# A change to a kernel

A Trainium2 kernel in Tile for eight cores. Each change is traced through the code before it is run; then its result is given, and at the end why.

## The inputs

From the reference program:

~~~python
D_MODEL = 1024
BATCH = 1
SEQ = 512
DEPTH = 1
DEC_BATCH = 1
DEC_SEQ = 1024
PAST_LEN = 128
GRID_W = 64
HEAD_DIM = 64
A_HEADS = 8
A_KV_HEADS = 2
A_GROUP = A_HEADS // A_KV_HEADS
B_HEADS = 8
NA_ROWS_MAX = 8
NA_COLS = 16
Q_BLOCK = 128
D_FF = 4 * D_MODEL
ROPE_THETA = 10000.0
ALPHA = (2 * DEPTH) ** 0.25
BETA = (8 * DEPTH) ** -0.25
EPS = 1e-6
A_Q = A_HEADS * HEAD_DIM
A_KV = A_KV_HEADS * HEAD_DIM
B_W = B_HEADS * HEAD_DIM
N_IN = A_Q + 2 * A_KV + 3 * B_W + 2 * D_MODEL
SPLIT_POINTS = [A_Q, A_Q + A_KV, A_Q + 2 * A_KV, A_Q + 2 * A_KV + B_W,
                A_Q + 2 * A_KV + 2 * B_W, A_Q + 2 * A_KV + 3 * B_W,
                A_Q + 2 * A_KV + 3 * B_W + D_MODEL]
RPB_R = 2 * NA_ROWS_MAX - 1
RPB_C = 2 * NA_COLS - 1
kernel_name = "hybrid_gqa_natten_deepnorm_encoder"
_drawn_inputs = setup_float32
def setup_float32(seed: int = 0) -> dict:
    key = jax.random.key(0)
    ks = jax.random.split(key, 20)
    f32 = jnp.float32
    nrm = lambda k, shape, s: jax.random.normal(k, shape, f32) * s
    return {
        "x_prompt": nrm(ks[0], (BATCH, SEQ, D_MODEL), 1.0),
        "x_sample": nrm(ks[1], (DEC_BATCH, DEC_SEQ, D_MODEL), 1.0),
        "c_prompt": nrm(ks[2], (BATCH, D_MODEL), 1.0),
        "c_sample": nrm(ks[3], (DEC_BATCH, D_MODEL), 1.0),
        "w_ada": nrm(ks[4], (DEPTH, D_MODEL, 6 * D_MODEL), 0.5 * D_MODEL ** -0.5),
        "b_ada": nrm(ks[5], (DEPTH, 6 * D_MODEL), 0.02),
        "w_in": nrm(ks[6], (DEPTH, D_MODEL, N_IN), D_MODEL ** -0.5),
        "q_norm_a": 1.0 + nrm(ks[7], (DEPTH, HEAD_DIM), 0.05),
        "k_norm_a": 1.0 + nrm(ks[8], (DEPTH, HEAD_DIM), 0.05),
        "rpb_b": nrm(ks[9], (DEPTH, B_HEADS, RPB_R, RPB_C), 0.1),
        "w_out_a": nrm(ks[10], (DEPTH, A_Q, D_MODEL), A_Q ** -0.5),
        "w_out_b": nrm(ks[11], (DEPTH, B_W, D_MODEL), B_W ** -0.5),
        "w_out": nrm(ks[12], (DEPTH, D_MODEL, D_MODEL), BETA * D_MODEL ** -0.5),
        "ln_mix_g": 1.0 + nrm(ks[13], (DEPTH, D_MODEL), 0.05),
        "ln_mix_b": nrm(ks[14], (DEPTH, D_MODEL), 0.02),
        "w_ff1": nrm(ks[15], (DEPTH, D_MODEL, D_FF), D_MODEL ** -0.5),
        "w_ff2": nrm(ks[16], (DEPTH, D_FF, D_MODEL), BETA * D_FF ** -0.5),
        "ln_ff_g": 1.0 + nrm(ks[17], (DEPTH, D_MODEL), 0.05),
        "ln_ff_b": nrm(ks[18], (DEPTH, D_MODEL), 0.02),
    }
def setup_float32(seed=0):
    import zlib
    import numpy as np
    out = dict(_drawn_inputs(seed))
    spreads = {}
    factors = {'q_norm_a': 8.0, 'k_norm_a': 8.0, 'rpb_b': 8.0, 'ln_mix_b': 2.807, 'ln_ff_b': 2.909}
    for name, (base, spread) in spreads.items():
        noise = np.random.default_rng([zlib.crc32(name.encode()), seed]).standard_normal(out[name].shape)
        drawn = base * np.exp(spread * noise) if base else spread * noise
        out[name] = __import__('jax').numpy.asarray(drawn.astype(out[name].dtype))
    for name, factor in factors.items():
        out[name] = (out[name] * factor).astype(out[name].dtype)
    return out
def setup_inputs():
    return {k: jnp.asarray(v).astype(jnp.bfloat16) for k, v in setup_float32(0).items()}
~~~

## The kernel

This version passes the check below.

~~~python
import numpy as np
import ml_dtypes
from concourse import mybir
import concourse.bass as bass
A = mybir.AluOpType
AF = mybir.ActivationFunctionType
AX = mybir.AxisListType.X
BF = mybir.dt.bfloat16
FH = mybir.dt.float16
F32 = mybir.dt.float32
W8 = ("core_a", "core_b", "hbm")
EPS = 1e-6
ALPHA = 2.0 ** 0.25
NEG = -1e30
def input_shard_spec():
    return {
        "x_sample": (None, W8, None),
        "x_prompt": (None, W8, None),
        "w_ada": (None, W8, None),
        "c_prompt": (None, W8),
        "c_sample": (None, W8),
        "rpb_b": (None, W8, None, None),
    }
def _consts():
    c = np.zeros((128, 832), np.float32)
    c[:, 0:128] = np.eye(128)
    for p in range(128):
        c[p, (128 if p < 64 else 704) + p % 64] = 1.0
        c[p, (192 if p < 64 else 768) + (p % 64 ^ 1)] = 1.0
        c[p, 256 + 64 * (p // 64):256 + 64 * (p // 64) + 64] = 1.0 / 64
    c[:, 384:512] = 1.0 / 1024
    for i in range(4):
        for dc in range(31):
            c[32 * i + dc, 512 + 78 + i - dc] = 1.0
    for q in range(64):
        cs = min(max(q - 8, 0), 48)
        m = np.full(64, NEG)
        m[cs:cs + 16] = 0.0
        c[q, 640:704] = m
        c[q + 64, 640:704] = m
    return c.astype(ml_dtypes.bfloat16)
def _rope():
    out = np.zeros((8, 128, 2, 192), np.float16)
    inv = 1.0 / (10000.0 ** (np.arange(16) * 2.0 / 32))
    for r in range(8):
        t = np.concatenate([np.arange(128) + 128 * r, np.arange(64) + 64 * r])
        ang = np.concatenate([(t // 64)[:, None] * inv[None], (t % 64)[:, None] * inv[None]], -1)
        for d in range(64):
            co, si = np.cos(ang[:, d // 2]), np.sin(ang[:, d // 2])
            for h in (0, 64):
                out[r, d + h, 0] = co
                out[r, d + h, 1] = si if d % 2 == 0 else -si
    return out
def kernel(tc, ins, outs):
    nc = tc.nc
    G = [list(range(8))]
    cst_d = nc.inline_tensor(_consts(), name="cst_d")
    rope_d = nc.inline_tensor(_rope(), name="rope_d")
    pid = nc.gpsimd.partition_id()
    V, S, P, T = nc.vector, nc.scalar, nc.gpsimd, nc.tensor
    with tc.sbuf_pool(name="sb", bufs=1) as sb, tc.psum_pool(name="pp", bufs=1) as pp, \
            tc.manual_schedule(engines={mybir.EngineType.SP}):
        def st(shape, dt, name, tag=None, bufs=1):
            return sb.tile(shape, dt, name=name, tag=tag or name, bufs=bufs)
        cnt = [0]
        PB = {"S": 3, "ST": 3, "O": 2}
        def ps(tag):
            cnt[0] += 1
            return pp.tile([128, 512], F32, name=f"ps{cnt[0]}", tag=tag, bufs=PB[tag])
        def mm(out, l, r, start=True, stop=True):
            return T.matmul(out, l, r, start=start, stop=stop, skip_group_check=True)
        rr = [0]
        def evac(out, in_, scale=None, eng=None):
            rr[0] += 1
            e = eng or ("act" if rr[0] % 2 else "dve")
            if e == "act":
                S.activation(out, in_, AF.Copy, scale=1.0 if scale is None else scale)
            elif scale is None:
                V.tensor_copy(out, in_)
            else:
                V.tensor_scalar(out=out, in0=in_, scalar1=float(scale), scalar2=None, op0=A.mult)
        eps = st([128, 1], F32, "eps")
        V.memset(eps[:], EPS)
        S.preload_act_table_set("natural_log_exp_and_others")
        wada1 = st([128, 4096], BF, "wada1", tag="w", bufs=12)
        wada2 = st([128, 4096], BF, "wada2", tag="w", bufs=12)
        cc_ = st([128, 2], BF, "cc_")
        xs = st([128, 1024], BF, "xs")
        xp = st([64, 1024], BF, "xp")
        cst = st([128, 832], BF, "cst")
        rope = st([128, 2, 192], FH, "rope")
        rows = st([50, 128], BF, "rows")
        rows2 = st([32, 128], BF, "rows2")
        rpb = st([16, 31], BF, "rpb")
        nc.sync.dma_start(out=cc_[:, 0:1], in_=ins["c_sample"][0].rearrange("(p o) -> p o", o=1))
        nc.scalar.dma_start(out=cc_[:, 1:2], in_=ins["c_prompt"][0].rearrange("(p o) -> p o", o=1))
        nc.sync.dma_start(out=xs[:], in_=ins["x_sample"][0])
        nc.scalar.dma_start(out=cst[:, 0:128], in_=cst_d[:, 0:128])
        nc.scalar.dma_start(out=wada1[:, 0:2048], in_=ins["w_ada"][0][:, 0:2048])
        nc.sync.dma_start(out=xp[:], in_=ins["x_prompt"][0])
        nc.sync.dma_start(out=rows[0:48], in_=ins["b_ada"][0].rearrange("(a b) -> a b", b=128))
        nc.scalar.dma_start(out=cst[:, 128:832], in_=cst_d[:, 128:832])
        nc.gpsimd.dma_start(out=rpb[0:15], in_=ins["rpb_b"][0, 0])
        nc.gpsimd.dma_start(out=rope[:], in_=rope_d[bass.ds(pid, 1)].rearrange("o p a b -> (o p) a b"))
        for i, nm in enumerate(["q_norm_a", "k_norm_a"]):
            nc.gpsimd.dma_start(out=rows[48 + i:49 + i].rearrange("p (j d) -> p j d", j=2),
                              in_=ins[nm][0:1].unsqueeze(1).to_broadcast([1, 2, 64]))
        ident = cst[:, 0:128]
        ones_d = cst[:, 384:512]
        NB = 12
        wch = {}
        pieces = []
        def wload(key, view, width=4096):
            t = sb.tile([128, 4096], BF, name=f"w_{key}", tag="w", bufs=NB)
            k = view.shape[1]
            n = view.shape[2]
            tv = t[:, 0:k * n].rearrange("p (k n) -> p k n", k=k)
            hk = k // 2
            for a, b in ((0, hk), (hk, k)):
                i = nc.sync.dma_start(out=tv[:, a:b], in_=view[:, a:b])
                if len(pieces) >= 2:
                    tc.add_manual_dep(i.ins, pieces[-2].ins.name,
                                      mybir.DependencyInfo(mybir.DependencyClass.Sync, mybir.DependencyReason.DATA),
                                      reason="")
                pieces.append(i)
            wch[key] = tv
        win_v = ins["w_in"][0].rearrange("(k p) n -> p k n", p=128)
        def load_win(j):
            wload(f"in{j}", win_v[:, :, 512 * j:min(4352, 512 * j + 512)])
        load_win(1)
        in1b = pieces[-1]
        load_win(0)
        load_win(2)
        load_win(3)
        load_win(4)
        load_win(5)
        nc.sync.dma_start(out=wada2[:], in_=ins["w_ada"][0][:, 2048:6144])
        XU = st([128, 2, 8, 192], BF, "XU")
        xT, uT = XU[:, 0], XU[:, 1]
        xa = st([128, 8, 192], BF, "xa")
        pcol = st([128, 50], F32, "pcol")
        gcol = st([128, 32], BF, "gcol")
        gcolf = st([128, 32], F32, "gcolf")
        BB = st([128, 960], BF, "BB")
        BU = st([128, 512], BF, "BU")
        raw = st([64, 15, 64], BF, "raw", tag="nb", bufs=2)
        rq = st([128, 2, 192], FH, "rq")
        rk = st([128, 2, 192], FH, "rk")
        bbv = BB[:].rearrange("p (r c) -> p r c", c=64)
        buv = BU[:].rearrange("p (r c) -> p r c", c=64)
        cf = st([128, 2], F32, "cf")
        ce = st([128, 2], F32, "ce")
        cs = st([128, 2], BF, "cs")
        ms1 = st([128, 32], F32, "ms1")
        md1 = st([128, 8, 32], F32, "md1")
        mod1 = st([128, 16, 2], F32, "mod1")
        rp4 = st([128, 64], BF, "rp4")
        P.memset(rp4[:], 0.0)
        def tr8(src, n, tag="S"):
            t = ps(tag)
            tb = t[:].bitcast(BF)
            for k in range(8):
                T.transpose(tb[:, n * k:n * k + n], src[0:n, 128 * k:128 * k + 128], ident[0:n, 0:n])
            return tb[:, 0:8 * n].rearrange("p (k n) -> p k n", k=8)
        wz = st([128, 512], BF, "wz", tag="npT", bufs=3)
        V.memset(wz[:], 0.0)
        def warm(n):
            t = ps("ST")
            for i in range(n):
                mm(t[:], wz[:, 0:128], wz[:])
        rawx = []
        def startup():
            S.activation(ce[:], cc_[:], AF.Exp, scale=-1.0)
            V.tensor_scalar(out=ce[:], in0=ce[:], scalar1=1.0, scalar2=None, op0=A.add)
            V.reciprocal(out=cf[:], in_=ce[:])
            V.tensor_tensor(out=cs[:], in0=cc_[:], in1=cf[:], op=A.mult)
            warm(10)
            m1 = ps("ST")
            for i in range(16):
                mm(m1[:, 2 * i:2 * i + 2], wada1[:, 128 * i:128 * i + 128], cs[:])
            bs = st([128, 2, 6], F32, "bs")
            mv = st([128, 2], F32, "mv")
            rs_ = st([128, 1], F32, "rs_")
            xhs = st([128, 1024], BF, "xhs")
            xhp = st([64, 1024], BF, "xhp")
            pst = st([64, 4], F32, "pst")
            for j in range(2):
                V.bn_stats(out=bs[:, j], in_=xs[:, 512 * j:512 * j + 512])
            V.bn_aggr(out=mv[:], in_=bs[:].rearrange("p a b -> p (a b)"))
            c1 = V.tensor_copy(ms1[:], m1[:, 0:32])
            tc.add_manual_dep(in1b.ins, c1.ins.name,
                              mybir.DependencyInfo(mybir.DependencyClass.Sync, mybir.DependencyReason.DATA), reason="")
            with tc.collective(replica_groups=G, shared_outs=[md1[:]], sems=1) as cc:
                inc = cc.remote_dma_broadcast_einops(md1[:], ms1[:], remote_sem=cc.sems[0], repeat="R p f -> S p R f")
                cc.wait_inc(cc.sems[0], inc, acquire=[md1[:]])
            S.activation(rs_[:], mv[:, 1:2], AF.Ln, bias=eps[:])
            S.activation(rs_[:], rs_[:], AF.Exp, scale=-0.5)
            S.activation(xhp[:], xp[:], AF.Identity, accum_out=pst[:, 0:1])
            V.tensor_scalar(out=xhs[:], in0=xs[:], scalar1=mv[:, 0:1], scalar2=rs_[:], op0=A.subtract, op1=A.mult)
            V.tensor_scalar(out=pst[:, 0:1], in0=pst[:, 0:1], scalar1=-1.0 / 1024, scalar2=None, op0=A.mult)
            S.activation(xhp[:], xp[:], AF.Square, bias=pst[:, 0:1], accum_out=pst[:, 1:2])
            S.activation(pst[:, 2:3], pst[:, 1:2], AF.Ln, scale=1.0 / 1024, bias=eps[0:64])
            S.activation(pst[:, 2:3], pst[:, 2:3], AF.Exp, scale=-0.5)
            warm(2)
            h = tr8(xhs, 128)
            V.tensor_copy(xT[:, :, 0:128], h)
            pc = ps("O")
            pcb = pc[:].bitcast(BF)
            T.transpose(pcb[:, 0:50], rows[0:50], ident[0:50, 0:50])
            V.tensor_copy(pcol[:], pcb[:, 0:50])
            V.tensor_scalar(out=pcol[:, 8:24], in0=pcol[:, 8:24], scalar1=1.0, scalar2=None, op0=A.add)
            V.tensor_scalar(out=pcol[:, 32:48], in0=pcol[:, 32:48], scalar1=1.0, scalar2=None, op0=A.add)
            V.tensor_scalar(out=xhp[:], in0=xp[:], scalar1=pst[:, 0:1], scalar2=pst[:, 2:3], op0=A.add, op1=A.mult)
            rx = tr8(xs, 128)
            h = tr8(xhp, 64)
            rxp = tr8(xp, 64)
            V.tensor_reduce(out=mod1[:], in_=md1[:].rearrange("p r (t c) -> p t c r", c=2), axis=AX, op=A.add)
            V.tensor_tensor(out=mod1[:], in0=mod1[:], in1=pcol[:, 0:16].unsqueeze(2).to_broadcast([128, 16, 2]), op=A.add)
            t = ps("O")
            T.transpose(t[:].bitcast(BF)[0:31, 0:15], rpb[0:15, 0:31], ident[0:15, 0:15])
            for k in range(8):
                V.tensor_scalar(out=uT[:, k, 0:128], in0=xT[:, k, 0:128], scalar1=mod1[:, 8 + k, 0:1],
                                scalar2=mod1[:, k, 0:1], op0=A.mult, op1=A.add)
                if k == 0:
                    V.tensor_copy(xT[:, :, 128:192], h)
                if k < 5:
                    S.activation(uT[:, k, 128:192], xT[:, k, 128:192], AF.Identity, scale=mod1[:, 8 + k, 1:2],
                                 bias=mod1[:, k, 1:2])
                else:
                    P.tensor_scalar(out=uT[:, k, 128:192], in0=xT[:, k, 128:192], scalar1=mod1[:, 8 + k, 1:2],
                                    scalar2=mod1[:, k, 1:2], op0=A.mult, op1=A.add)
            for i in range(4):
                V.tensor_copy(rp4[32 * i:32 * i + 31, 15 * i:15 * i + 15], t[:].bitcast(BF)[0:31, 0:15])
            rawx.extend((rx, rxp))
            V.tensor_scalar(out=rk[:], in0=rope[:], scalar1=pcol[:, 49:50], scalar2=None, op0=A.mult)
            V.tensor_scalar(out=rq[:], in0=rope[:], scalar1=pcol[:, 48:49], scalar2=0.125, op0=A.mult, op1=A.mult)
        def bias_mm():
            for hf in range(2):
                t = ps("O")
                for c in range(8):
                    c0 = 32 * hf + 4 * c
                    mm(t[0:64, 60 * c:60 * c + 60], cst[:, 512 + 63 - c0:512 + 127 - c0], rp4[:, 0:60])
                S.activation(raw[:, :, 32 * hf:32 * hf + 32], t[0:64, 0:480].rearrange("p (c r) -> p r c", r=15), AF.Copy)
        def bias_tables():
            mk = cst[0:64, 640:704].unsqueeze(1)
            V.tensor_tensor(out=bbv[0:64], in0=raw[:], in1=mk.to_broadcast([64, 15, 64]), op=A.add)
            V.tensor_copy(bbv[64:128, 1:15], bbv[0:64, 0:14])
            V.tensor_copy(buv[0:64], bbv[0:64, 3:11])
            V.tensor_copy(buv[64:128], bbv[0:64, 3:11])
        def gparams():
            pc = ps("O")
            pcb = pc[:].bitcast(BF)
            T.transpose(pcb[:, 0:32], rows2[0:32], ident[0:32, 0:32])
            S.activation(gcol[:], pcb[:, 0:32], AF.Copy)
            S.activation(gcolf[:], pcb[:, 0:32], AF.Copy)
        P.memset(BB[64:128, 0:64], 0.0)
        SQK = st([128, 2, 8, 192], FH, "SQK")
        sQA, sKA = SQK[0:64, 0], SQK[0:64, 1]
        sQB = st([128, 8, 192], BF, "sQB")
        sKB = st([128, 8, 192], BF, "sKB")
        sV = st([128, 8, 192], BF, "sV")
        qa_s = st([128, 1024], FH, "qa_s")
        qa_p = st([128, 512], FH, "qa_p")
        ka_s = st([128, 1024], FH, "ka_s")
        ka_p = st([128, 512], FH, "ka_p")
        for t_, v_ in ((qa_s, 0.0), (qa_p, 0.0), (ka_s, 256.0), (ka_p, 256.0)):
            V.memset(t_[64:128], v_)
        qb_s = st([128, 1024], BF, "qb_s")
        qb_p = st([128, 512], BF, "qb_p")
        kb_s = st([128, 1024], BF, "kb_s")
        kb_p = st([128, 512], BF, "kb_p")
        v_s = st([128, 1024], BF, "v_s", tag="xhp")
        v_p = st([128, 512], BF, "v_p")
        tg = st([128, 16, 192], BF, "tg")
        NM = st([128, 12, 65], FH, "NM")
        V.memset(NM[:], 0.0)
        mxs = st([128, 12, 2], F32, "mxs")
        oSA = st([128, 8, 64], BF, "oSA", tag="md1")
        oSB = st([128, 8, 64], BF, "oSB")
        oPA = st([64, 8, 64], BF, "oPA")
        oPB = st([64, 8, 64], BF, "oPB")
        rec = st([128, 12], F32, "rec")
        nbm = st([128, 12, 4], F32, "nbm")
        nbr = st([128, 12], F32, "nbr")
        VT = st([128, 19, 129], BF, "VT")
        P.memset(VT[:, :, 64:65], 1.0)
        oaP = st([64, 512], BF, "oaP")
        obP = st([64, 512], BF, "obP")
        pcy = [0]
        def proj(i, tag=None, t=None, k0=0, k1=8):
            if t is None:
                pcy[0] += 1
                t = ps(tag or ("ST", "ST", "ST", "S")[pcy[0] % 4])
            ch = wch[f"in{i // 4}"]
            c = (i % 4) * 128
            for k in range(k0, k1):
                mm(t[:, 0:192], ch[:, k, c:c + 128], uT[:, k], start=(k == 0), stop=(k == 7))
            return t
        rst = {}
        def ropeA(i):
            t = proj(i)
            sq = st([128, 192], BF, f"sq{i}", tag="sq", bufs=2)
            S.activation(sq[:], t[:, 0:192], AF.Square)
            rst[i] = [t, sq]
        def ropeB(i):
            t, sq = rst[i]
            r = ps("O")
            mm(r[:, 0:192], cst[:, 256:384], sq[:])
            rl = st([128, 192], F32, f"rl{i}", tag="rl", bufs=2)
            S.activation(rl[:], r[:, 0:192], AF.Ln, bias=eps[:])
            S.activation(rl[:], rl[:], AF.Exp, scale=-0.5)
            qn = st([128, 192], FH, f"qn{i}", tag="qn", bufs=2)
            V.tensor_tensor(out=qn[:], in0=t[:, 0:192], in1=rl[:], op=A.mult)
            ab = st([128, 2, 192], FH, f"ab{i}", tag="ab", bufs=2)
            tab = rk if i == 4 else rq
            V.tensor_tensor(out=ab[:], in0=qn[:].unsqueeze(1).to_broadcast([128, 2, 192]), in1=tab[:], op=A.mult)
            rst[i] = ab
        def ropeC(i):
            ab = rst[i]
            o = [ps("S"), ps("S")]
            for m_, st_ in ((0, True), (1, False)):
                for h in range(2):
                    c_ = (128, 704)[h] + 64 * m_
                    mm(o[h][0:64, 0:192], cst[:, c_:c_ + 64], ab[:, m_], start=st_, stop=not st_)
            for h in range(2):
                if i == 4:
                    evac(sKA[:, 4 * h], o[h][0:64, 0:192], eng="act")
                    V.tensor_copy(sKA[:, 4 * h + 1:4 * h + 4], sKA[:, 4 * h].unsqueeze(1).to_broadcast([64, 3, 192]))
                else:
                    evac(sQA[:, 2 * i + h], o[h][0:64, 0:192], eng=("act", "dve")[h])
        def bproj(j):
            dst, b, scale = (sQB, 6, 0.125) if j < 4 else (sKB, 10, None)
            t = proj(b + j % 4)
            e = ("act", "dve")[j % 2]
            evac(dst[64:128, 2 * (j % 4)], t[0:64, 0:192], scale, eng=e)
            evac(dst[64:128, 2 * (j % 4) + 1], t[64:128, 0:192], scale, eng=e)
        def vproj(j):
            if j == 0:
                t = proj(5)
                for g_ in range(2):
                    evac(sV[0:64, 4 * g_], t[64 * g_:64 * g_ + 64, 0:192], eng="act")
                    V.tensor_copy(sV[0:64, 4 * g_ + 1:4 * g_ + 4], sV[0:64, 4 * g_].unsqueeze(1).to_broadcast([64, 3, 192]))
            else:
                t = proj(13 + j)
                for g_ in range(2):
                    evac(sV[64:128, 2 * (j - 1) + g_], t[64 * g_:64 * g_ + 64, 0:192], eng=("act", "dve")[j % 2])
        def a2a(pairs):
            outs_ = [d for d, _ in pairs]
            with tc.collective(replica_groups=G, shared_outs=outs_, sems=len(pairs)) as cc:
                incs = []
                for i, (d, s_) in enumerate(pairs):
                    incs.append(cc.remote_dma_broadcast_einops(d, s_, remote_sem=cc.sems[i], rearrange="R p S f -> S p R f"))
                for i, (d, s_) in enumerate(pairs):
                    cc.wait_inc(cc.sems[i], incs[i], acquire=[d])
        def r8(ap):
            return ap.rearrange("p (r f) -> p r f", r=8)
        KD = {"p": (qa_p, ka_p, qb_p, kb_p, 4, 8), "s": (qa_s, ka_s, qb_s, kb_s, 8, 0)}
        def gS(kind, t, j):
            q, k, _, _, nkt, b = KD[kind]
            ix = b + t
            s_ = ps("S")
            mm(s_[:], q[:, 128 * t:128 * t + 128], k[:, 512 * j:512 * j + 512])
            V.tensor_reduce(out=mxs[:, ix, j:j + 1], in_=s_[:], axis=AX, op=A.max)
            if kind == "s" and j == 1:
                V.tensor_tensor(out=mxs[:, ix, 0:1], in0=mxs[:, ix, 0:1], in1=mxs[:, ix, 1:2], op=A.max)
            if kind == "p" or j == 1:
                V.tensor_scalar(out=NM[:, ix, 64:65], in0=mxs[:, ix, 0:1], scalar1=-1.0 / 256, scalar2=None, op0=A.mult)
        def gN(kind, h):
            q, b = KD[kind][0], KD[kind][5]
            t = ps("O")
            for j in range(4):
                mm(t[0:65, 128 * j:128 * j + 128], NM[:, b + 4 * h + j], ident)
            S.activation(q[64:65, 512 * h:512 * h + 512], t[64:65, :], AF.Copy)
        pts = {}
        def gT(kind, h, j):
            q, k = KD[kind][0:2]
            if j == 0:
                pts[kind, h] = st([128, 8, 512], BF, f"pt{kind}{h}", tag="pt", bufs=2)
            s_ = ps("ST")
            mm(s_[:], k[:, 128 * j:128 * j + 128], q[:, 512 * h:512 * h + 512])
            S.activation(pts[kind, h][:, j], s_[:], AF.Exp)
        def o_dst(sd, pd, kind, t):
            if kind == "s":
                return [(slice(0, 128), sd[:, t])]
            return [(slice(0, 64), pd[:, 2 * t]), (slice(64, 128), pd[:, 2 * t + 1])]
        gpo = {}
        def gPV(kind, h, t):
            nkt, b = KD[kind][4:6]
            pt = pts[kind, h]
            if t == 0:
                gpo[kind, h] = ps("O")
            o = gpo[kind, h]
            for j in range(nkt):
                mm(o[:, 65 * t:65 * t + 65], pt[:, j, 128 * t:128 * t + 128], VT[:, b + j, 0:65], start=(j == 0), stop=(j == nkt - 1))
            if t == 3:
                ix = b + 4 * h
                ov = o[:, 0:260].rearrange("p (t d) -> p t d", t=4)
                V.reciprocal(out=rec[:, ix:ix + 4], in_=ov[:, :, 64])
                if kind == "s":
                    V.tensor_tensor(out=oSA[:, 4 * h:4 * h + 4], in0=ov[:, :, 0:64],
                                    in1=rec[:, ix:ix + 4].unsqueeze(2).to_broadcast([128, 4, 64]), op=A.mult)
                else:
                    pv = oPA[:].rearrange("p (t o) d -> p o t d", o=2)
                    for o_ in range(2):
                        sl = slice(64 * o_, 64 * o_ + 64)
                        V.tensor_tensor(out=pv[:, o_], in0=ov[sl, :, 0:64],
                                        in1=rec[sl, ix:ix + 4].unsqueeze(2).to_broadcast([64, 4, 64]), op=A.mult)
        def vtrans(n0):
            if n0 < 12:
                src, o0 = (v_s, 0) if n0 < 8 else (v_p, 8)
                t = ps("O")
                tb = t[:].bitcast(BF)
                for j in range(4):
                    c = 128 * (n0 - o0 + j)
                    T.transpose(tb[:, 128 * j:128 * j + 128], src[:, c:c + 128], ident)
                sv = tb[:, 0:512].rearrange("p (j d) -> p j d", j=4)
                S.activation(VT[:, n0:n0 + 4, 0:64], sv[:, :, 0:64], AF.Copy)
                S.activation(VT[:, n0:n0 + 4, 65:129], sv[:, :, 64:128], AF.Copy)
            else:
                t = ps("O")
                tb = t[:].bitcast(BF)
                for j in range(7):
                    T.transpose(tb[:, 128 * j:128 * j + 128], v_s[:, 64 + 128 * j:192 + 128 * j], ident)
                S.activation(VT[:, 12:19, 65:129], tb[:, 0:896].rearrange("p (j d) -> p j d", j=7)[:, :, 64:128], AF.Copy)
        def nprep0():
            V.memset(qb_s[0:64], 0.0)
            V.memset(qb_p[0:64], 0.0)
            V.memset(kb_p[0:64], 0.0)
            V.memset(kb_s[0:64, 960:1024], 0.0)
        def nprep():
            lo = qb_s[0:64].rearrange("p (t h c) -> p t h c", t=8, h=2)[:, 2:6, 1]
            hi = qb_s[64:128].rearrange("p (t h c) -> p t h c", t=8, h=2)[:, 2:6, 1]
            V.tensor_copy(lo, hi)
            V.memset(hi, 0.0)
            V.tensor_copy(kb_s[0:64, 0:960], kb_s[64:128, 64:1024])
        nst = {}
        def win(kind, t):
            r = 2 * t
            rows_ = 16 if kind == "s" else 8
            return r, min(max(r - 4, 0), rows_ - 8), min(max(r - 3, 0), rows_ - 8)
        def nS(kind, t):
            q, k, b = KD[kind][2], KD[kind][3], KD[kind][5]
            ix = b + t
            r, w0, w1 = win(kind, t)
            s_ = ps("S")
            mm(s_[:], q[:, 128 * t:128 * t + 128], k[:, 64 * w0:64 * w0 + 512])
            if w0 == w1:
                off = (w0 - r + 7) * 64
                bias = BB[:, off:off + 512]
            else:
                bias = BU[:]
            sb_ = st([128, 512], F32, f"nb{ix}", tag="nb", bufs=2)
            V.tensor_tensor_reduce(out=sb_[:], in0=s_[:], in1=bias, scale=1.0, scalar=NEG, op0=A.add, op1=A.max,
                                   accum_out=nbm[:, ix, 0:1])
            V.tensor_scalar(out=nbm[:, ix, 1:2], in0=nbm[:, ix, 0:1], scalar1=-1.0, scalar2=None, op0=A.mult)
            nst[ix] = sb_
        def nE(kind, t):
            ix = KD[kind][5] + t
            p_ = st([128, 512], BF, f"np{ix}", tag="np", bufs=4)
            S.activation(p_[:], nst[ix][:], AF.Exp, bias=nbm[:, ix, 1:2], accum_out=nbm[:, ix, 2:3])
            nst[ix] = p_
        def nT(kind, t):
            ix = KD[kind][5] + t
            tp_ = ps("O")
            tb = tp_[:].bitcast(BF)
            for j in range(4):
                T.transpose(tb[:, 128 * j:128 * j + 128], nst[ix][:, 128 * j:128 * j + 128], ident)
            pT = st([128, 512], BF, f"npT{ix}", tag="npT", bufs=3)
            evac(pT[:], tb[:, 0:512], eng=("act", "dve")[t % 2])
            nst[ix] = pT
        def nPV(kind, t):
            ix = KD[kind][5] + t
            o = ps("O")
            diff = win(kind, t)[1] != win(kind, t)[2]
            for u in range(2):
                r, w0, w1 = win(kind, t + u)
                pT = nst[ix + u]
                v0 = 8 if kind == "p" else w0 // 2
                for j in range(4):
                    if diff:
                        mm(o[:, 128 * u:128 * u + 128], pT[:, 128 * j:128 * j + 128], VT[:, v0 + j:v0 + j + 13:12, 65:129],
                           start=(j == 0), stop=(j == 3))
                    else:
                        mm(o[:, 128 * u:128 * u + 64], pT[:, 128 * j:128 * j + 128], VT[:, v0 + j, 65:129],
                           start=(j == 0), stop=(j == 3))
            V.reciprocal(out=nbr[:, ix:ix + 2], in_=nbm[:, ix:ix + 2, 2])
            rb = nbr[:, ix:ix + 2].unsqueeze(2)
            ov = o[:, 0:256].rearrange("p (t w d) -> p t w d", t=2, w=2)
            if kind == "s" and not diff:
                V.tensor_tensor(out=oSB[:, t:t + 2], in0=ov[:, :, 0], in1=rb.to_broadcast([128, 2, 64]), op=A.mult)
            else:
                for o_ in range(2):
                    sl = slice(64 * o_, 64 * o_ + 64)
                    if kind == "s":
                        d = oSB[sl, t:t + 2]
                    else:
                        d = oPB[:, 2 * t:2 * t + 4].rearrange("p (t o) d -> p o t d", o=2)[:, o_]
                    V.tensor_tensor(out=d, in0=ov[sl, :, o_ if diff else 0], in1=rb[sl].to_broadcast([64, 2, 64]), op=A.mult)
        ms2 = st([128, 64], F32, "ms2")
        md2 = st([128, 8, 64], F32, "md2", tag="xhs")
        mod2 = st([128, 32, 2], F32, "mod2")
        def mod2_send():
            m2 = ps("O")
            for i in range(32):
                mm(m2[:, 2 * i:2 * i + 2], wada2[:, 128 * i:128 * i + 128], cs[:])
            V.tensor_copy(ms2[:], m2[:, 0:64])
            with tc.collective(replica_groups=G, shared_outs=[md2[:]], sems=1) as cc:
                inc = cc.remote_dma_broadcast_einops(md2[:], ms2[:], remote_sem=cc.sems[0], repeat="R p f -> S p R f")
                cc.wait_inc(cc.sems[0], inc, acquire=[md2[:]])
        def mod2_recv():
            V.tensor_reduce(out=mod2[:], in_=md2[:].rearrange("p r (t c) -> p t c r", c=2), axis=AX, op=A.add)
            V.tensor_tensor(out=mod2[:], in0=mod2[:], in1=pcol[:, 16:48].unsqueeze(2).to_broadcast([128, 32, 2]), op=A.add)
            V.tensor_scalar(out=mod2[:, 0:8], in0=mod2[:, 0:8], scalar1=0.5, scalar2=None, op0=A.mult)
        gps = {}
        def gate(i, hf):
            if hf == 0:
                gps[i] = proj(18 + i, "ST", None, 0, 4)
            else:
                t = proj(18 + i, None, gps[i], 4, 8)
                S.activation(tg[:, i], t[:, 0:192], AF.Tanh, scale=0.5)
        def kview(w, r0, r1, c0, c1):
            return ins[w][0][r0:r1, c0:c1].rearrange("(k p) n -> p k n", p=128)
        for j in range(6, 9):
            load_win(j)
        for i, nm in enumerate(["ln_mix_g", "ln_mix_b", "ln_ff_g", "ln_ff_b"]):
            nc.sync.dma_start(out=rows2[8 * i:8 + 8 * i], in_=ins[nm][0].rearrange("(a b) -> a b", b=128))
        wload("oa", kview("w_out_a", 0, 512, 0, 1024))
        wload("ob", kview("w_out_b", 0, 512, 0, 1024))
        wload("wo0", kview("w_out", 0, 1024, 0, 512))
        wload("wo1", kview("w_out", 0, 1024, 512, 1024))
        slots = [[] for _ in range(44)]
        def at(i, f, *a):
            slots[i].append((f, a))
        D = [("g", "p", t, 0) for t in range(4)]
        g8 = [("g", "s", t, j) for t in range(8) for j in range(2)]
        n12 = [("n", "p", t) for t in range(4)] + [("n", "s", t) for t in range(8)]
        for h in range(2):
            for i in range(4):
                D += [g8[8 * h + 2 * i], n12[4 * h + i], g8[8 * h + 2 * i + 1]]
        D += n12[8:]
        for i in range(4):
            at(6 + i, gT, "p", 0, i)
        for j in range(8):
            at(18 + j, gT, "s", 0, j)
            at(30 + j, gT, "s", 1, j)
        at(5, gN, "p", 0)
        at(17, gN, "s", 0)
        at(29, gN, "s", 1)
        for i, d in enumerate(D):
            if d[0] == "g":
                at(i, gS, *d[1:])
            else:
                at(i, nS, *d[1:])
                at(i + 1, nE, *d[1:])
                at(max(i + 3, 13 + d[2] // 2 if d[1] == "p" else 0), nT, *d[1:])
                if d[2] % 2:
                    at(max(i + 4, 14 + d[2] // 2 if d[1] == "p" else 0), nPV, d[1], d[2] - 1)
        for i, t in enumerate((8, 0, 4, 12)):
            at(11 + i // 2, vtrans, t)
        for t in range(4):
            at(15, gPV, "p", 0, t)
            at(28, gPV, "s", 0, t)
            at(40, gPV, "s", 1, t)
        at(20, a2a, [(r8(oaP[:]), oPA[:]), (r8(obP[:]), oPB[:])])
        at(22, mod2_send)
        at(3, nprep)
        at(34, mod2_recv)
        at(28, gparams)
        fill = [(vproj, (j,)) for j in range(5)] + [(a2a, ([(r8(v_s[:]), sV[:, :, 0:128]), (r8(v_p[:]), sV[:, :, 128:192])],))]
        fill += [(gate, (i, hf)) for i in (0, 1, 2, 3, 8, 9, 10, 11, 4, 5, 6, 7, 12, 13, 14, 15) for hf in range(2)]
        with tc.manual_schedule(engines={mybir.EngineType.PE, mybir.EngineType.Activation, mybir.EngineType.DVE}):
            startup()
            with nc.named_scope("qkv"):
                ropeA(4)
                bproj(0)
                bproj(1)
                ropeB(4)
                S.activation(xa[:, :, 0:128], rawx[0], AF.Copy, scale=ALPHA)
                S.activation(xa[:, :, 128:192], rawx[1], AF.Copy, scale=ALPHA)
                vproj(0)
                ropeA(0)
                ropeA(1)
                ropeC(4)
                ropeB(0)
                ropeA(2)
                ropeB(1)
                ropeC(0)
                ropeA(3)
                ropeB(2)
                ropeC(1)
                bproj(2)
                ropeB(3)
                ropeC(2)
                bproj(3)
                bproj(4)
                ropeC(3)
                a2a([(r8(ka_s[0:64]), sKA[:, :, 0:128]), (r8(qa_s[0:64]), sQA[:, :, 0:128]),
                     (r8(ka_p[0:64]), sKA[:, :, 128:192]), (r8(qa_p[0:64]), sQA[:, :, 128:192])])
                bias_mm()
                nprep0()
                for j in range(5, 8):
                    bproj(j)
                bias_tables()
                a2a([(r8(qb_s[64:128]), sQB[64:128, :, 0:128]), (r8(kb_s[64:128]), sKB[64:128, :, 0:128]),
                     (r8(qb_p[64:128]), sQB[64:128, :, 128:192]), (r8(kb_p[64:128]), sKB[64:128, :, 128:192])])
                vproj(1)
                vproj(2)
            cyc = [0]
            dtags = ["S", "ST"]
            def dps():
                cyc[0] += 1
                return ps(dtags[cyc[0] % len(dtags)])
            GR = {"p": (128, 64, 1), "s": (0, 128, 0), "s0": (0, 64, 0), "s1": (64, 64, 0)}
            def gsl(grp):
                c0, n, ci = GR[grp]
                return slice(c0, c0 + n), n, ci
            mix = st([128, 8, 192], BF, "mix", tag="sV")
            OTp = st([128, 2, 4, 64], BF, "OTp", tag="sKB")
            def attn_out(grp, oa, ob):
                sl, n, ci = gsl(grp)
                opp, opt, wop = {}, {}, {}
                def ot(i, k):
                    if grp == "p":
                        return OTp[:, i, k]
                    return H_[i][:, 3072 + 128 * k:3200 + 128 * k]
                def tr():
                    for i, o in ((0, oa), (1, ob)):
                        t = dps()
                        tb = t[:].bitcast(BF)
                        for j in range(4):
                            T.transpose(tb[:, n * j:n * j + n], o[0:n, 128 * j:128 * j + 128], ident[0:n, 0:n])
                        d = OTp[:, i].rearrange("p k n -> p (k n)") if grp == "p" else H_[i][:, 3072:3584]
                        evac(d, tb[:, 0:4 * n], eng=("act", "dve")[i])
                def op(g4, i, j0, j1):
                    w = ("oa", "ob")[i]
                    if j0 == 0:
                        opp[i] = dps()
                    for j in range(j0, j1):
                        for k in range(4):
                            mm(opp[i][:, n * j:n * j + n], wch[w][:, k, 128 * (4 * g4 + j):128 * (4 * g4 + j) + 128], ot(i, k),
                               start=(k == 0), stop=(k == 3))
                    if j1 < 4:
                        return
                    tt = st([128, 512], BF, f"t{i}{grp}{g4}", tag=("np", "npT")[i], bufs=(4, 3)[i])
                    opt[i] = tt[:, 0:4 * n].rearrange("p (j n) -> p j n", j=4)
                    V.scalar_tensor_tensor(out=opt[i], in0=tg[:, 8 * i + 4 * g4:8 * i + 4 * g4 + 4, sl], scalar=1.0,
                                           in1=opp[i][:, 0:4 * n].rearrange("p (j n) -> p j n", j=4), op0=A.add, op1=A.mult)
                    if i:
                        V.tensor_tensor(out=mix[:, 4 * g4:4 * g4 + 4, sl], in0=opt[0], in1=opt[1], op=A.add)
                def wo(f, h):
                    if h == 0:
                        wop[f] = dps()
                    t = wop[f]
                    for k in range(4 * h, 4 * h + 4):
                        mm(t[:, 0:n], wch[f"wo{f // 4}"][:, k, 128 * (f % 4):128 * (f % 4) + 128], mix[:, k, sl], start=(k == 0), stop=(k == 7))
                    if h == 0:
                        return
                    V.scalar_tensor_tensor(out=Y1[:, f, 0, sl], in0=t[:, 0:n], scalar=mod2[:, f, ci:ci + 1], in1=xa[:, f, sl], op0=A.mult, op1=A.add)
                    if f % 2:
                        S.activation(Y1[:, f - 1:f + 1, 1, sl], Y1[:, f - 1:f + 1, 0, sl], AF.Square)
                    if f >= 4:
                        stat(grp, Y1, f - 4)
                def ws():
                    for k in range(4, 8):
                        stat(grp, Y1, k)
                ops = [lambda g4=g4, i=i, h=h: op(g4, i, 2 * h, 2 * h + 2) for g4 in range(2) for i in range(2) for h in range(2)]
                order = [(0, 0), (1, 0), (2, 0), (3, 0)]
                for f in range(8):
                    order.append((f, 1))
                    if f < 4:
                        order.append((f + 4, 0))
                return [tr] + ops, [lambda f=f, h=h: wo(f, h) for f, h in order], ws
            fill = fill[3:]
            p_ops, p_wo, p_tail = attn_out("p", oaP, obP)
            fill += [(f, ()) for f in p_ops]
            fi = 0
            for i, sl in enumerate(slots):
                n = 3 if i == 1 else 99 if i == 43 else 0 if i in (2, 5) else 1
                for _ in range(n):
                    if fi < len(fill):
                        f, a_ = fill[fi]
                        fi += 1
                        with nc.named_scope("F_" + f.__name__):
                            f(*a_)
                for f, a_ in sl:
                    with nc.named_scope(f.__name__):
                        f(*a_)
            oaS = st([128, 512], BF, "oaS", tag="qb_p")
            obS = st([128, 512], BF, "obS", tag="kb_p")
            with nc.named_scope("a2aOs"):
                a2a([(r8(oaS[:]), oSA[:]), (r8(obS[:]), oSB[:])])
            S.preload_act_table_set("natural_log_exp_and_others")
            for j in range(8):
                wload(f"f1{j}", kview("w_ff1", 0, 1024, 512 * j, 512 * j + 512))
            for j in range(8):
                wload(f"f2{j}", kview("w_ff2", 512 * j, 512 * j + 512, 0, 1024))
            H_ = [st([128, 4096], BF, f"H{i}", tag="pt", bufs=2) for i in range(2)]
            Hf = H_
            Hk = [h_[:, 0:3072].rearrange("p (k n) -> p k n", k=16) for h_ in Hf]
            Y1 = st([128, 8, 2, 192], BF, "Y1", tag="XU")
            X1 = st([128, 8, 2, 192], BF, "X1", tag="SQK")
            xn = st([128, 8, 192], BF, "xn")
            x1a = st([128, 8, 192], BF, "x1a", tag="sQB")
            u2 = st([128, 8, 192], BF, "u2", tag="sKB")
            m2b = st([128, 16, 2], BF, "m2b")
            def H(i, sl):
                return Hk[i // 16][:, i % 16, sl]
            stp = {}
            def stat(grp, y, k):
                sl, n, ci = gsl(grp)
                if k == 0:
                    stp[grp] = ps("O")
                mm(stp[grp][:, 0:2 * n], ones_d, y[:, k, :, sl], start=(k == 0), stop=(k == 7))
            def bn_(col, n):
                return col.unsqueeze(2).to_broadcast([128, 8, n])
            def ln_steps(grp, y, out, gcols, bcols, gf, bf_):
                sl, n, ci = gsl(grp)
                cnt[0] += 1
                u = cnt[0]
                mu = st([128, 128], BF, f"mu{u}", tag="mu", bufs=2)
                mf = st([128, 128], F32, f"mf{u}", tag="mf", bufs=1)
                va = st([128, 128], F32, f"va{u}", tag="va", bufs=2)
                rb = st([128, 128], BF, f"rb{u}", tag="rb", bufs=2)
                def s1():
                    t, t2 = stp[grp][:, 0:n], stp[grp][:, n:2 * n]
                    S.activation(mf[:, 0:n], t[:, 0:n], AF.Square)
                    V.tensor_copy(mu[:, 0:n], t[:, 0:n])
                    V.tensor_tensor(out=va[:, 0:n], in0=t2[:, 0:n], in1=mf[:, 0:n], op=A.subtract)
                def hv(h):
                    return slice(4 * h, 4 * h + 4)
                def b4(ap):
                    return ap[:, 0:n].unsqueeze(1).to_broadcast([128, 4, n])
                def s2(h):
                    if h == 0:
                        S.activation(va[:, 0:n], va[:, 0:n], AF.Ln, bias=eps[:])
                        S.activation(rb[:, 0:n], va[:, 0:n], AF.Exp, scale=-0.5)
                    V.tensor_tensor(out=xn[:, hv(h), sl], in0=y[:, hv(h), 0, sl], in1=b4(mu), op=A.subtract)
                def s3(h):
                    V.tensor_tensor(out=xn[:, hv(h), sl], in0=xn[:, hv(h), sl], in1=b4(rb), op=A.mult)
                def s4(h):
                    k = 3 + h
                    P.tensor_scalar(out=out[:, k, sl], in0=xn[:, k, sl], scalar1=gf[:, k:k + 1], scalar2=bf_[:, k:k + 1], op0=A.mult, op1=A.add)
                    for k in ((0, 1), (2,))[h]:
                        S.activation(out[:, k, sl], xn[:, k, sl], AF.Identity, scale=gf[:, k:k + 1], bias=bf_[:, k:k + 1])
                    if h == 0:
                        V.tensor_tensor(out=xn[:, 5:8, sl], in0=xn[:, 5:8, sl], in1=gcols[:, 5:8].unsqueeze(2).to_broadcast([128, 3, n]), op=A.mult)
                    else:
                        V.tensor_tensor(out=out[:, 5:8, sl], in0=xn[:, 5:8, sl], in1=bcols[:, 5:8].unsqueeze(2).to_broadcast([128, 3, n]), op=A.add)
                return [s1] + [lambda f=f, h=h: f(h) for f in (s2, s3, s4) for h in range(2)]
            def mid_steps(grp):
                sl, n, ci = gsl(grp)
                a_ = ln_steps(grp, Y1, X1[:, :, 0], gcol[:, 0:8], gcol[:, 8:16], gcolf[:, 0:8], gcolf[:, 8:16])
                def q(h):
                    if h == 0:
                        S.activation(X1[:, 0:4, 1, sl], X1[:, 0:4, 0, sl], AF.Square)
                    else:
                        V.tensor_tensor(out=X1[:, 4:8, 1, sl], in0=X1[:, 4:8, 0, sl], in1=X1[:, 4:8, 0, sl], op=A.mult)
                def m():
                    for k in range(8):
                        stat(grp, X1, k)
                b_ = ln_steps(grp, X1, u2, m2b[:, 8:16, ci], m2b[:, 0:8, ci], mod2[:, 16:24, ci], mod2[:, 8:16, ci])
                def xa1():
                    P.tensor_scalar(out=x1a[:, :, sl], in0=X1[:, :, 0, sl], scalar1=ALPHA, scalar2=None, op0=A.mult)
                return a_ + [lambda: q(0), lambda: q(1)] + [m] + b_ + [xa1]
            def ff1(grp):
                sl, n, ci = gsl(grp)
                gw = 256 // n
                t_ = [None]
                def t1(i):
                    if i % gw == 0:
                        t_[0] = dps()
                    t = t_[0]
                    o = i % gw
                    for k in range(8):
                        mm(t[:, n * o:n * o + n], wch[f"f1{i // 4}"][:, k, 128 * (i % 4):128 * (i % 4) + 128], u2[:, k, sl], start=(k == 0), stop=(k == 7))
                    if o < gw - 1:
                        return
                    rl = st([128, 256], BF, f"rl{grp}{i}", tag="rlu", bufs=3)
                    S.activation(rl[:, 0:gw * n], t[:, 0:gw * n], AF.Relu)
                    rv = rl[:, 0:gw * n].rearrange("p (g n) -> p g n", g=gw)
                    V.tensor_tensor(out=Hk[i // 16][:, i % 16 - gw + 1:i % 16 + 1, sl], in0=rv, in1=rv, op=A.mult)
                return [lambda i=i: t1(i) for i in range(32)]
            zz = st([128, 128], BF, "zz", tag="v_p")
            V.memset(zz[:], 0.0)
            hold = [None]
            def ff2a(f):
                if f == 0:
                    hold[0] = ps("O")
                    mm(hold[0][:], zz[:], wch["f20"][:, 0, 0:512], start=True, stop=False)
                for k in range(16):
                    mm(hold[0][:, 64 * f:64 * f + 64], wch[f"f2{k // 4}"][:, k % 4, 128 * f:128 * f + 128], H(k, gsl("p")[0]),
                       start=False, stop=False)
            def ff2(grp, row0, o_):
                sl, n, ci = gsl(grp)
                gi = ("p", "s0", "s1").index(grp)
                tt = [None]
                st8 = st([64, 8, 6], F32, f"st8{grp}", tag="st8", bufs=1)
                mv = st([64, 4], F32, f"fmv{grp}", tag="fmv", bufs=2)
                def tr(f):
                    if f == 0:
                        tt[0] = ps("ST")[:].bitcast(BF)
                    T.transpose(tt[0][:, 128 * f:128 * f + 128], Y2[:, gi, f], ident)
                    V.bn_stats(out=st8[:, f], in_=tt[0][0:64, 128 * f:128 * f + 128])
                def t1(f):
                    if grp == "p":
                        t, k0 = hold[0][:, 64 * f:64 * f + 64], 16
                    else:
                        t, k0 = dps(), 0
                    for k in range(k0, 32):
                        mm(t[:, 0:n], wch[f"f2{k // 4}"][:, k % 4, 128 * f:128 * f + 128], H(k, sl), start=(k == k0 and k0 == 0), stop=(k == 31))
                    V.scalar_tensor_tensor(out=Y2[:, gi, f, 0:64], in0=t[:, 0:n], scalar=mod2[:, 24 + f, ci:ci + 1], in1=x1a[:, f, sl], op0=A.mult, op1=A.add)
                    if f:
                        tr(f - 1)
                yc = st([64, 1024], BF, f"yc{grp}", tag="qa_s")
                ysb = st([64, 1024], BF, f"ysb{grp}", tag="nb", bufs=2)
                C = [slice(0, 512), slice(512, 1024)]
                def f0():
                    tr(7)
                    V.bn_aggr(out=mv[:, 0:2], in_=st8[:].rearrange("p a b -> p (a b)"))
                    S.activation(mv[:, 2:3], mv[:, 1:2], AF.Ln, bias=eps[0:64])
                    S.activation(mv[:, 2:3], mv[:, 2:3], AF.Exp, scale=-0.5)
                    f1(0)
                    V.scalar_tensor_tensor(out=mv[:, 3:4], in0=mv[:, 0:1], scalar=-1.0, in1=mv[:, 2:3], op0=A.mult, op1=A.mult)
                tq = st([64, 512], F32, f"tq{grp}", tag="ka_s")
                def f1(h):
                    if h == 0:
                        V.scalar_tensor_tensor(out=tq[:], in0=tt[0][0:64, C[0]], scalar=mv[:, 0:1], in1=gR[:, C[0]], op0=A.subtract, op1=A.mult)
                    else:
                        S.activation(yc[:, C[1]], tt[0][0:64, C[1]], AF.Identity, scale=mv[:, 2:3], bias=mv[:, 3:4])
                def f2(h):
                    if h == 0:
                        V.scalar_tensor_tensor(out=ysb[:, C[0]], in0=tq[:], scalar=mv[:, 2:3], in1=bR[:, C[0]], op0=A.mult, op1=A.add)
                    else:
                        V.tensor_tensor(out=yc[:, C[1]], in0=yc[:, C[1]], in1=gR[:, C[1]], op=A.mult)
                        V.tensor_tensor(out=ysb[:, C[1]], in0=yc[:, C[1]], in1=bR[:, C[1]], op=A.add)
                def f3():
                    ev = [sb.tile([64, 8, 512], BF, name=f"ev{grp}{hf}", tag="w", bufs=NB) for hf in range(2)]
                    with tc.collective(replica_groups=G, shared_outs=[ev[0][:], ev[1][:]], sems=2) as cc:
                        inc = [cc.remote_dma_broadcast_einops(ev[hf][:], ysb[:, 512 * hf:512 * hf + 512], remote_sem=cc.sems[hf],
                                                              repeat="R p f -> S p R f") for hf in range(2)]
                        for hf in range(2):
                            cc.wait_inc(cc.sems[hf], inc[hf], acquire=[ev[hf][:]])
                    tok = o_.shape[1] // 8
                    ov = o_[0].rearrange("(r p) d -> p r d", p=tok)
                    for hf in range(2):
                        nc.sync.dma_start(out=ov[row0:row0 + 64, :, 512 * hf:512 * hf + 512], in_=ev[hf][:])
                return [lambda f=f: t1(f) for f in range(8)], [[f0], [lambda: f1(1), lambda: f2(0)], [lambda: f2(1), f3]]
            def run(name, main, side=()):
                side = list(side)
                for i, f in enumerate(main):
                    with nc.named_scope(name):
                        f()
                    for f2 in (side[i] if i < len(side) else ()):
                        with nc.named_scope(name + "_side"):
                            f2()
            V.tensor_copy(m2b[:], mod2[:, 8:24])
            run("attn_out_p", p_wo)
            s_ops, s_wo, s_tail = attn_out("s", oaS, obS)
            m_ = mid_steps("p")
            run("attn_out_s", s_ops + s_wo, [[p_tail], [m_[0]], [m_[1]], [m_[2]], [m_[3]], [m_[4]], [m_[5]], [], [m_[6]],
                                             [m_[7]], [m_[8]], [], [], [], [m_[9]], [], [m_[10]], [m_[11]], [m_[12]], [m_[13]], [m_[14]], [m_[15]], [m_[16]], [m_[17]]])
            m_ = mid_steps("s")
            m_ = [s_tail] + m_[:9] + [None] * 12 + m_[9:]
            run("ff1_p", ff1("p") + [lambda f=f: ff2a(f) for f in range(8)], [[f] if f else [] for f in m_])
            run("ff1_s", ff1("s"))
            dtags[:] = ["S"]
            Y2 = st([128, 3, 8, 128], BF, "Y2", tag="XU")
            V.memset(Y2[:, :, :, 64:128], 0.0)
            gR = st([64, 1024], BF, "gR", tag="qb_s")
            bR = st([64, 1024], BF, "bR", tag="kb_s")
            nc.sync.dma_start(out=gR[:], in_=ins["ln_ff_g"][0:1].to_broadcast([64, 1024]))
            nc.sync.dma_start(out=bR[:], in_=ins["ln_ff_b"][0:1].to_broadcast([64, 1024]))
            prev = []
            for grp, row0, o_ in (("p", 0, outs[0]), ("s0", 0, outs[1]), ("s1", 64, outs[1])):
                main, fin = ff2(grp, row0, o_)
                run("ff2_" + grp, main, prev)
                prev = fin
            run("fin", [f for l_ in prev for f in l_])
~~~

## The check

Each version is built for the chip and then run in the instruction-level simulator with its race detector on. The run must end, and the outputs must be finite and agree with the reference within bounds. A version can fail by a data race, a semaphore race, a deadlock, NaN or inf, wrong values, a read of memory that it has not written, or a refusal by the build. The simulator fills memory that was never written with NaN and refuses most reads of bytes that still belong to an earlier tile. Tile gives a tile its slot at its first write; tiles of one tag take their slots in the order in which the code first writes them, while other ready work may be reordered; a deadlock over slots is found when the kernel is built.

## Change 1, to the kernel above

~~~diff
--- before.py
+++ after.py
@@ -783,6 +783,8 @@
             zz = st([128, 128], BF, "zz", tag="v_p")
             V.memset(zz[:], 0.0)
             hold = [None]
+            g2p = st([128, 8], F32, "g2p")
+            V.tensor_copy(g2p[:], mod2[:, 24:32, 1])
             def ff2a(f):
                 if f == 0:
                     hold[0] = ps("O")
@@ -808,6 +810,8 @@
                         t, k0 = dps(), 0
                     for k in range(k0, 32):
                         mm(t[:, 0:n], wch[f"f2{k // 4}"][:, k % 4, 128 * f:128 * f + 128], H(k, sl), start=(k == k0 and k0 == 0), stop=(k == 31))
+                    if grp == "p":
+                        return
                     V.scalar_tensor_tensor(out=Y2[:, gi, f, 0:64], in0=t[:, 0:n], scalar=mod2[:, 24 + f, ci:ci + 1], in1=x1a[:, f, sl], op0=A.mult, op1=A.add)
                     if f:
                         tr(f - 1)
@@ -844,7 +848,14 @@
                     ov = o_[0].rearrange("(r p) d -> p r d", p=tok)
                     for hf in range(2):
                         nc.sync.dma_start(out=ov[row0:row0 + 64, :, 512 * hf:512 * hf + 512], in_=ev[hf][:])
-                return [lambda f=f: t1(f) for f in range(8)], [[f0], [lambda: f1(1), lambda: f2(0)], [lambda: f2(1), f3]]
+                def pe():
+                    hv_ = hold[0][:].rearrange("p (f n) -> p f n", f=8)
+                    V.tensor_tensor(out=Y2[:, gi, :, 0:64], in0=hv_, in1=g2p[:].unsqueeze(2).to_broadcast([128, 8, 64]), op=A.mult)
+                    V.tensor_tensor(out=Y2[:, gi, :, 0:64], in0=Y2[:, gi, :, 0:64], in1=x1a[:, :, sl], op=A.add)
+                def ptr():
+                    for f in range(7):
+                        tr(f)
+                return [lambda f=f: t1(f) for f in range(8)], ([[pe], [ptr]] if grp == "p" else []) + [[f0], [lambda: f1(1), lambda: f2(0)], [lambda: f2(1), f3]]
             def run(name, main, side=()):
                 side = list(side)
                 for i, f in enumerate(main):
~~~

### Trace

1. The diff, hunk by hunk.
 - Hunk 1 adds `g2p`, [128, 8] fp32 in SBUF under its own tag, filled on VectorE from `mod2[:, 24:32, 1]`.
 - Hunk 2 makes `t1(f)` for group "p" return after its matmuls. The eviction to `Y2` and `tr(f - 1)` are skipped. It touches the hold bank (tag "O"), `Y2`, `tt` (tag "ST") and `st8` (tag "st8").
 - Hunk 3 adds `pe`, two VectorE operations over all eight column blocks, and `ptr`, which runs `tr(0)` to `tr(6)`. For "p" the tail list becomes `[[pe], [ptr], [f0], [f1(1), f2(0)], [f2(1), f3]]`.

2. `g2p`. `mod2` was filled by `mod2_recv` at slot 34, whose last write to columns 24..31 is the add of `pcol`; the halving touches only 0:8. The copy comes later in code order on VectorE and Tile tracks the data dependency. Index 1 on the last axis matches `ci = 1` of `GR["p"]`. The tile costs 32 bytes per partition. The values are those that `mod2[:, 24 + f, ci:ci + 1]` gave.

3. Operands of `pe`. `hold[0]` is a [128, 512] fp32 bank, so `p (f n)` with f=8 gives n=64, matching `hold[0][:, 64 * f:64 * f + 64]`. `Y2[:, gi, :, 0:64]` is [128, 8, 64], and `g2p[:].unsqueeze(2).to_broadcast([128, 8, 64])` fits it. The first operation has one PSUM input, the second none; the Trainium skill's PSUM page permits at most one tensor input from PSUM on VectorE. `x1a[:, :, sl]` with columns 128:192 is [128, 8, 64]. The product is rounded to bf16 before the add, a small loss only. These operands are legal.

4. Life of the hold bank. `ff2a(0)` zeroes it through `mm(hold[0][:], zz[:], ...)`; `t1(f)` for "p" adds k = 16..31 with `start=False`. Previously each block was read after its last matmul; now `pe` reads all eight afterwards. Does any later "O" allocation need this slot before `pe`? "O" has two buffers, and `ff2` takes none: `tr` uses "ST" and `dps` uses "S" because `dtags[:] = ["S"]`. The bank stays held harmlessly, and the matmuls precede the read by a tracked dependency.

5. Order in which the tails run. The driver calls `run("ff2_" + grp, main, prev)`, and `run` does `f()` for main item i, then the side items of index i. The "p" run has no side work. For "s0" the sequence is:
 - i=0: s0 `t1(0)`, then p `pe`
 - i=1: s0 `t1(1)`, then p `ptr`
 - i=2: s0 `t1(2)`, then p `f0`
 - i=3 and i=4: the rest of the p tail
 
 Before the change p `f0` stood at i=0, and the seven `tr` calls of "p" were inside the "p" run.

6. Does s0 `t1(1)` touch anything that the p tail still needs? For s0 the early return is not taken, so `if f: tr(f - 1)` runs `tr(0)`. That takes a bank by `tt[0] = ps("ST")`, transposes, and issues `V.bn_stats(out=st8[:, f], ...)` into `st8s0`.

7. The PSUM side of that. `tt` is a separate list per `ff2` call, so s0 and p have separate "ST" tiles. Three buffers exist and at most two of these are live at i=1 (earlier "ST" users, ff1 included, have finished reading in program order). No shortage arises here.

8. The SBUF side: `st8 = st([64, 8, 6], F32, f"st8{grp}", tag="st8", bufs=1)`. One slot serves st8p, st8s0 and st8s1. A tile takes the slot at its first write. First writes in code order are now:
 - i=1 main: s0 `tr(0)` writes `st8s0[:, 0]`
 - i=1 side: p `ptr`, `tr(0)` writes `st8p[:, 0]`
 
 Nothing has written `st8p` earlier, because hunk 2 removed every `tr` from p's `t1`. So `st8s0` takes the only slot.

9. When is the slot freed? The release of `st8s0` depends on all its accessors. These are `bn_stats` for f=0..6 in s0's `t1(1)`..`t1(7)`, f=7 in s0's `f0`, and the reader `V.bn_aggr(out=mv[:, 0:2], in_=st8[:]...)` in the same `f0`. That `f0` is in s0's tail, run at i=0 of the "s1" run, long after p `ptr`.

10. Can VectorE pass over the p write and do the s0 work first? The code is inside `tc.manual_schedule(engines={PE, Activation, DVE})`, so the VectorE stream follows the code order. The p `bn_stats` in `ptr` must wait for the slot; s0's remaining `bn_stats` and its `bn_aggr` stand behind it on the same engine. With the VectorE order pinned by `tc.manual_schedule`, the later instructions cannot overtake. The release can never come: a cycle.

11. Would another slot order avoid it? If the slot went to `st8p` first, by the order of the `tile()` calls, the `bn_stats` of s0 `tr(0)` would wait for p's `bn_aggr` in `f0` at i=2, which stands later on VectorE. The cycle remains in that direction also. The interleaving of the two lifetimes over one slot is what is fatal.

12. Why did the earlier code escape? p wrote `st8p` for f=0..6 in its own run; at i=0 of s0, `t1(0)` skips `tr`, then p `f0` finished with `tr(7)` and `bn_aggr`. Only at i=1 did s0 `tr(0)` write `st8s0`. The lifetimes did not overlap.

13. Remaining shared tags. `mv` ("fmv", two buffers) is first written in each `f0`, and those stay in group order. `yc` on tag "qa_s", `tq` on "ka_s" and `ysb` ("nb", two buffers) are written only in the tails; p's tail ends at i=4 of s0 and s0's starts in s1. These stay ordered.

14. `Y2` padding `Y2[:, :, :, 64:128]` is zeroed before, and `pe` fills 0:64 before `ptr` transposes the full 128 columns, so no unwritten byte would be read.

15. Weighing. Operands, values and PSUM use hold up. The single `st8` slot is claimed by s0 one step before p needs it, while s0's release stands behind p's write on the in-order VectorE stream. This is certain on every schedule and does not depend on timing. The forecast is a deadlock over the slot of tag "st8", found when the kernel is built.

Verdict before the run: it deadlocks (chance of passing: 3 in 100).

### Result

The version deadlocked.

~~~text
concourse.bass_interp.DeadlockException: Deadlock detected!
Tile st8p_3025 (needed by I-3250, InstBNStats from kernel.py::805) is waiting for a slot of tag 'st8' of pool 'sb' (bufs=1); all of that tag's slots are held by st8s0_3166.
If the tiles on a line above must be live at the same time, raise bufs= for their tag or give some of them another tag.
Core 0, ins I-3251, InstMatmult from kernel.py::804 deadlocked waiting for instruction I-3250, InstBNStats from kernel.py::805 to complete in instruction I-3251
Core 0, ins I-3252, InstBNStats from kernel.py::805 deadlocked waiting for instruction I-3251, InstMatmult from kernel.py::804 to complete in instruction I-3252
Core 0, ins I-3252, InstBNStats from kernel.py::805 deadlocked waiting for instruction I-3250, InstBNStats from kernel.py::805 to start in instruction I-3252
Core 0, ins I-3253, InstMatmult from kernel.py::804 deadlocked waiting for instruction I-3252, InstBNStats from kernel.py::805 to complete in instruction I-3253
Core 0, ins I-3253, InstMatmult from kernel.py::804 deadlocked waiting for instruction I-3251, InstMatmult from kernel.py::804 to start in instruction I-3253
Core 0, ins I-3254, InstBNStats from kernel.py::805 deadlocked waiting for instruction I-3251, InstMatmult from kernel.py::804 to complete in instruction I-3254
Core 0, ins I-3254, InstBNStats from kernel.py::805 deadlocked waiting for instruction I-3252, InstBNStats from kernel.py::805 to start in instruction I-3254
Core 0, ins I-3254, InstBNStats from kernel.py::805 deadlocked waiting for instruction I-3250, InstBNStats fro
~~~

## Trying a fix

Steps 8 to 10 found it: `st8s0_3166` holds the one 'st8' slot that `st8p_3025` needs for I-3250. The "p" statistics need separate storage. Tag "nbm" is finished after `nPV` and is equally 192 bytes, so it serves without more SBUF.

~~~diff
--- before.py
+++ after.py
@@ -797,5 +797,5 @@
                 gi = ("p", "s0", "s1").index(grp)
                 tt = [None]
-                st8 = st([64, 8, 6], F32, f"st8{grp}", tag="st8", bufs=1)
+                st8 = st([64, 8, 6], F32, f"st8{grp}", tag="nbm" if grp == "p" else "st8", bufs=1)
                 mv = st([64, 4], F32, f"fmv{grp}", tag="fmv", bufs=2)
                 def tr(f):
~~~

`st8p` then waits only for the neighbourhood softmax statistics, whose last reader precedes ff2 in code order; `st8s0` and `st8s1` stay disjoint on "st8". No byte of SBUF is added. At most two "ST" banks hold transposed tails, of three. Remaining risks are the extra bf16 rounding in `pe` and an SBUF total that `g2p` leaves about 512 bytes below 208 KiB. Chance of passing: 90 in 100.

The patched version passed the check.

The run confirms that separate storage for the "p" statistics ends the deadlock and that the patched program gives correct values; it was not run on a chip. The patch cures the fault and keeps the whole change. "About 512 bytes below 208 KiB" is an estimate that the run does not confirm. Issuing `pe`, `ptr` and p's `f0` together at i=0 would also part the lifetimes, but give up their spread over three items.

## Why change 1 failed

A tile keeps its slot until its last accessor, so two tiles of a `bufs=1` tag may not have interleaved lifetimes on an engine held to code order. The early return for "p" and the move of `tr` into side work made them interleave. Before the change, p's `f0` read the statistics at i=0 of the s0 run, ahead of the first `tr` of s0.

On a chip. The build stops while the instructions are being ordered, so no program exists and nothing reaches a chip.

The trace in hindsight. Steps 8 to 10 decided it, and they hold. Step 11 reasoned about the opposite slot order, which the message does not show, so that branch was not run. Steps 3, 4, 7, 13 and 14 closed the operands, the hold bank, "ST", the other tags and the `Y2` padding; the patched version keeps all those lines and passed, so the check found no fault there.

To carry over. When a tile's first write moves into side work that is interleaved with the next group's main loop, list the first write and the last access of each tile under every tag that the groups share. Check that no access which must free a slot stands, on an in-order engine or through a dependency, behind the first write that waits for that slot. With `bufs=1` a single overlap on one in-order engine is enough; with more buffers, count how many lifetimes overlap.
